# A change to a kernel

A Trainium2 kernel in raw Bass. Each change is traced through the code before it is run; then its result is given, and at the end why.

## The inputs

From the reference program:

~~~python
D_MODEL = 1024
BATCH = 1
SEQ = 512
DEPTH = 1
DEC_BATCH = 8
DEC_SEQ = 8
PAST_LEN = 4096
PAGE_SIZE = 128
N_META = 16
NORM_EPS = 1e-6
CONV_A_DIM = D_MODEL
CONV_A_W = 3
SSD_INNER = 2 * D_MODEL
SSD_HEADDIM = 64
SSD_HEADS = SSD_INNER // SSD_HEADDIM
SSD_STATE = 128
SSD_GROUPS = 4
SSD_HPG = SSD_HEADS // SSD_GROUPS
SSD_CONV_W = 4
SSD_CONV_DIM = SSD_INNER + 2 * SSD_GROUPS * SSD_STATE
SSD_CHUNK = 128
IN_DIM = 3 * CONV_A_DIM + SSD_INNER + SSD_CONV_DIM + SSD_HEADS + 2 * D_MODEL
PEER_HEADS = 8
N_KEYS = 128
N_EXPERTS = N_KEYS * N_KEYS
PEER_TOPK = 16
PEER_QDIM = 256
PEER_HALF = PEER_QDIM // 2
PEER_BLOCK = 256
kernel_name = 'hybrid_shortconv_ssd_peer_step'
_drawn_inputs = setup_inputs
def setup_inputs(seed: int = 0) -> dict:
    key = jax.random.key(seed)
    ks = jax.random.split(key, 32)
    f32 = jnp.float32
    nrm = lambda k, shape, scale: jax.random.normal(k, shape, f32) * scale
    dt_init = jnp.exp(jax.random.uniform(ks[10], (DEPTH, SSD_HEADS), f32, math.log(1e-3), math.log(1e-1)))
    return {
        'x_prompt': nrm(ks[0], (BATCH, SEQ, D_MODEL), 1.0),
        'x_sample': nrm(ks[1], (DEC_BATCH, DEC_SEQ, D_MODEL), 1.0),
        'state_conv_a': nrm(ks[2], (DEPTH, DEC_BATCH, CONV_A_W - 1, CONV_A_DIM), 1.0),
        'state_conv_ssd': nrm(ks[3], (DEPTH, DEC_BATCH, SSD_CONV_W - 1, SSD_CONV_DIM), 1.0),
        'state_ssm': nrm(ks[4], (DEPTH, DEC_BATCH, SSD_HEADS, SSD_HEADDIM, SSD_STATE), 0.1),
        'meta_tokens': nrm(ks[5], (N_META, D_MODEL), 1.0),
        'norm_mix_w': 1.0 + nrm(ks[6], (DEPTH, D_MODEL), 0.02),
        'w_in': nrm(ks[7], (DEPTH, D_MODEL, IN_DIM), D_MODEL ** -0.5),
        'conv_a_w': nrm(ks[8], (DEPTH, CONV_A_W, CONV_A_DIM), CONV_A_W ** -0.5),
        'w_a_out': nrm(ks[9], (DEPTH, CONV_A_DIM, D_MODEL), CONV_A_DIM ** -0.5),
        'ssd_conv_w': nrm(ks[11], (DEPTH, SSD_CONV_W, SSD_CONV_DIM), SSD_CONV_W ** -0.5),
        'ssd_conv_b': nrm(ks[12], (DEPTH, SSD_CONV_DIM), 0.01),
        'ssd_dt_bias': dt_init + jnp.log(-jnp.expm1(-dt_init)),
        'ssd_a_log': jnp.log(jax.random.uniform(ks[13], (DEPTH, SSD_HEADS), f32, 1.0, 16.0)),
        'ssd_d': 1.0 + nrm(ks[14], (DEPTH, SSD_HEADS), 0.1),
        'ssd_norm_w': 1.0 + nrm(ks[15], (DEPTH, SSD_INNER), 0.02),
        'w_ssd_out': nrm(ks[16], (DEPTH, SSD_INNER, D_MODEL), SSD_INNER ** -0.5),
        'w_o': nrm(ks[17], (DEPTH, D_MODEL, D_MODEL), D_MODEL ** -0.5),
        'norm_ffn_w': 1.0 + nrm(ks[18], (DEPTH, D_MODEL), 0.02),
        'peer_w_q': nrm(ks[19], (DEPTH, D_MODEL, PEER_HEADS * PEER_QDIM), D_MODEL ** -0.5),
        'peer_sub_keys': nrm(ks[20], (DEPTH, PEER_HEADS, 2, N_KEYS, PEER_HALF), PEER_HALF ** -0.5),
        'peer_u': nrm(ks[21], (DEPTH, N_EXPERTS, D_MODEL), D_MODEL ** -0.5),
        'peer_v': nrm(ks[22], (DEPTH, N_EXPERTS, D_MODEL), PEER_HEADS ** -0.5),
        'norm_final_w': 1.0 + nrm(ks[23], (D_MODEL,), 0.02),
    }
def setup_inputs(seed=0):
    import zlib
    import numpy as np
    out = dict(_drawn_inputs(seed))
    spreads = {}
    factors = {'ssd_conv_b': 3.666, 'ssd_norm_w': 8.775, 'norm_final_w': 24.361, 'norm_ffn_w': 12.853}
    for name, (base, spread) in spreads.items():
        noise = np.random.default_rng([zlib.crc32(name.encode()), seed]).standard_normal(out[name].shape)
        drawn = base * np.exp(spread * noise) if base else spread * noise
        out[name] = __import__('jax').numpy.asarray(drawn.astype(out[name].dtype))
    for name, factor in factors.items():
        out[name] = (out[name] * factor).astype(out[name].dtype)
    return out
~~~

## The kernel

This version passes the check below. Parts that the changes do not touch are left out, as marked.

~~~python
from contextlib import ExitStack
import concourse.bass as bass
from concourse import mybir
ALU = mybir.AluOpType
ACT = mybir.ActivationFunctionType
AX = mybir.AxisListType
F32 = mybir.dt.float32
F32R = mybir.dt.float32r
BF16 = mybir.dt.bfloat16
U32 = mybir.dt.uint32
P = 128
D = 1024
KT = D // P
N_META, SEQ = 16, 512
DEC_B, DEC_L = 8, 8
TP = N_META + SEQ
TS = DEC_B * DEC_L
T = TP + TS
HF = T // 2
HP = TP - HF
TK = T - N_META
HK = TK // 2
EPS = 1e-6
HEADS, HEADDIM, STATE = 32, 64, 128
GROUPS, HPG = 4, 8
GW = HPG * HEADDIM
XT = 2 * D // P
CT = XT + 2 * GROUPS
HA, HS = 2, 3
LA = HA + TP + DEC_B * (HA + DEC_L)
LS = HS + TP + DEC_B * (HS + DEC_L)
# ... lines 32 to 47 stand in the diff
U_DT = 0
U_PRE = U_DT + N_DT
# ... lines 50 to 55 left out
U_WQ = U_WO + N_WO
U_PEER = U_WQ + N_WQ
UNITS = U_PEER + 2 * NKEYS
PARKED = [*range(U_PRE, U_XBC), *range(U_PARK, U_GA)]
L_WO = U_SO + KT
L_SHIFT = U_WO - L_WO
TURN0 = 4
# ... lines 63 to 73 stand in the diff
        def at(name, off, shape, dt=F32):
            n = 4
            for s in shape[1:]:
                n *= s
            assert base + off + n <= end, (name, off + n, end - base)
            return nc.alloc_sbuf_tensor_at(name, shape, dt, offset=base + off)
        def sem(name):
            return ctx.enter_context(nc.semaphore(name))
        TW = 4 * T
        LSB, LAB = ((4 * w + 31) // 32 * 32 for w in (LS, LA))
        def stack(start):
            pos = [start]
            def put(name, shape, dt=F32):
                n = 4
                for s in shape[1:]:
                    n *= s
                r = at(name, pos[0], shape, dt)
                pos[0] += (n + 31) // 32 * 32
                return r
            return put, pos
        const, pos = stack(0)
        ident = const("ident", [P, P])
# ... lines 96 to 99 left out
        iota = const("iota", [P, P])
        ones_r = const("ones", [P, P], F32R)
        ones = ones_r[:].bitcast(F32)
# ... lines 103 to 108 stand in the diff
        news = const("news", [P, CT, 1 + DEC_B, HS])
        R_HT = pos[0]
        R_RING = R_HT + 2 * KT * TW
        R_XS = R_RING + (RAW + 4) * 4 * D
        R1 = R_XS + XT * TW
        R_TMP = R1 + 2 * KT * TW
        R_X = R_TMP + 18400
        R_MA = R_X + KT * TW
# ... lines 117 to 120 left out
        g_hi = at("g_hi", R_HT, [P, KT, TK], F32R)
        g_lo = at("g_lo", R_HT + KT * TW, [P, KT, TK], F32R)
        raw = at("raw", R_RING, [P, RAW, D])
        w_hi = at("w_hi", R_RING + RAW * 4 * D, [P, 2, D], F32R)
        w_lo = at("w_lo", R_RING + (RAW + 2) * 4 * D, [P, 2, D], F32R)
# ... lines 126 to 168 left out
        zb = [at(f"zb{i}", R_X + 4 * i * TW, [P, 4, TK]) for i in range(2)]
        n_lo = at("n_lo", R_HT, [P, XT, T], F32R)
        sqg = [at(f"sqg{i}", R_HT + (XT - 4 + i) * TW, [P, TK]) for i in range(4)]
        mt = [at(f"mt{i}", R_TMP + i * TW, [P, TK]) for i in range(2)]
# ... lines 173 to 179 stand in the diff
        top = tk("top", [P, 2 * PH, TOPK])
        topi = tk("topi", [P, 2 * PH, TOPK], U32)
        topf = tk("topf", [P, 2 * PH, TOPK])
        best = tk("best", [P, PH, TOPK])
        besti = tk("besti", [P, PH * TOPK], U32)
        bsel = tk("bsel", [P, 2, PH * TOPK], U32)
# ... lines 186 to 204 stand in the diff
        acck = [ps[:, 0:2, 0:HK], ps[:, 2:4, 0:HK]]
        ssp = ps[:, 4:6, 0:HF]
# ... lines 207 to 212 stand in the diff
        s_whi = sem("weights_hi")
        s_w = sem("weights_split")
        s_unit = sem("unit_used")
        s_accf = [sem("acc0_read"), sem("acc1_read")]
# ... lines 217 to 233 left out
        s_h = sem("normed_split")
# ... lines 235 to 275 left out
        s_sc = sem("scores_ready")
        s_scs = sem("scores_copied")
        s_be = sem("softmax_shifted")
        s_bx = sem("softmax_exp")
        s_pk = sem("picks_ready")
        s_pkT = sem("picks_turned")
        s_pks = sem("picks_copied")
# ... lines 283 to 293 stand in the diff
        s_x2 = sem("x_after_experts")
        s_yo = sem("y_ready")
        s_yd = [sem("y_stored0"), sem("y_stored1")]
        s_out = sem("states_stored")
        block = ctx.enter_context(nc.Block())
        def halves(a):
            return a.rearrange("p (a t) -> p a t", a=2)
# ... lines 301 to 304 left out
        def kept(a):
            return a[:, N_META:]
# ... lines 307 to 336 left out
        def _(pool):
            chain = [0]
            def link(ins):
                chain[0] += 1
                ins.then_inc(s_pc, 1)
                pool.wait_ge(s_pc, chain[0])
# ... lines 343 to 362 left out
            def split_unit(r, s, landed, used, hi_done):
                pool.wait_ge(ld[r], landed)
                if used is not None:
                    pool.wait_ge(s_unit, used)
                pool.sem_inc(s_wbeg, 1)
                pool.tensor_scalar(w_hi[:, s, :], raw[:, r, :], 1.0, 1.0, ALU.mult, ALU.mult).then_inc(s_whi, 1)
                pool.wait_ge(s_whi, hi_done)
                pool.tensor_tensor(w_lo[:, s, :], raw[:, r, :], w_hi[:, s, :].bitcast(F32), ALU.subtract)\
# ... lines 371 to 381 stand in the diff
            def unit(n, L, mov_hi, mov_lo, k0=0, start=True, stop=True, slot=None, par=None,
                     ks=(0, KT)):
                s = n % 2 if slot is None else slot
                par = L % 2 if par is None else par
                all_tokens = n is not None and n < U_GA and n not in PARKED[N_A:]
                a, w_ = (acc[par], HF) if all_tokens else (acck[par], HK)
                t0 = 0 if all_tokens or mov_hi.shape[2] == TK else N_META
                for k in range(*ks):
                    wh, wl = (w[:, s, k * P:(k + 1) * P] for w in (w_hi, w_lo))
                    for i, (w, m) in enumerate(((wh, mov_hi), (wh, mov_lo), (wl, mov_hi))):
                        for h in range(2):
                            last = mm(a[:, h, :], w, m[:, k0 + k, t0 + h * w_:t0 + (h + 1) * w_],
                                      start=start and k == 0 and i == 0, stop=stop and k == KT - 1 and i == 2)
                if ks[1] == KT:
                    last.then_inc(s_unit, 1)
            def part(n, k0, k1, mov=(h_hi, h_lo), L=None):
                L = n if L is None else L
                if k0 == 0:
                    if L >= 2:
                        pe.wait_ge(s_accf[L % 2], L // 2)
                    pe.wait_ge(s_w, n + 1)
# ... lines 403 to 578 left out
            two_tiles(U_WQ, U_WQ - L_SHIFT, (g_hi, g_lo), KT)
            for j in range(2, N_WQ):
                tile(U_WQ + j, U_WQ - L_SHIFT + j, g_hi, g_lo)
# ... lines 582 to 648 stand in the diff
        @block.scalar
        def _(act):
            chain = [0]
            def link(ins):
                chain[0] += 1
                ins.then_inc(s_ac, 1)
                act.wait_ge(s_ac, chain[0])
            def square(i, src):
# ... lines 657 to 663 left out
                act.activation(squares_of(i), src, ACT.Square).then_inc(s_sq, 1)
# ... lines 665 to 816 left out
            act.wait_ge(s_unit, U_AO)
# ... lines 818 to 820 left out
            for g in range(GROUPS):
                for j in range(4 * g, 4 * g + 4):
# ... lines 823 to 827 left out
                    act.activation(kept(n_hi[:, j, :]), hf[j % 2][:, 0:TK], ACT.Copy).then_inc(s_nhi, 1)
            for j in range(KT):
                act.wait_ge(s_mf, j + 1)
                act.activation(m_hi[:, j, :], ma[:, j, :], ACT.Copy).then_inc(s_mhi, 1)
            act.dma_start(x[:], xT).then_inc(s_xr, 16)
            for k in range(KT):
                act.wait_ge(s_x1, k + 1)
                square(KT + XT + k, kept(x[:, k, :]))
            deviation(1 + GROUPS)
# ... lines 837 to 906 stand in the diff
                act.dma_start(gbuf[:, hb].rearrange("p b i t -> p b (i t)"),
                              gate_dram[bass.ds(g * 2 + hb, 1)].rearrange("a p b i -> (a p) b i"))\
                    .then_inc(s_gl[hb], 16)
# ... lines 910 to 919 stand in the diff
                        hi_part(0, u, 0)
                if i in (2, 4):
                    act.wait_ge(s_p, 2 * i)
# ... lines 923 to 940 stand in the diff
            deviation(2 + GROUPS)
# ... lines 942 to 944 left out
            act.wait_ge(s_out, 48)
# ... lines 946 to 948 left out
        def _(dve):
            chain = [0]
            def link(ins):
                chain[0] += 1
                ins.then_inc(s_dc, 1)
                dve.wait_ge(s_dc, chain[0])
# ... lines 955 to 1133 left out
            for i in range(KT):
# ... lines 1135 to 1138 left out
                C, X, B = (cxb[i % 2][:, a, :] for a in range(3))
# ... lines 1140 to 1183 left out
            for j in range(KT):
                L = U_SO + j
# ... lines 1186 to 1192 left out
                tt_(m_lo[:, j, :], ma[:, j, :], m_hi[:, j, :].bitcast(F32), ALU.subtract).then_inc(s_m, 1)
            dve.wait_ge(s_xr, 16)
            def add_squares(r, k):
                a = KT * (r - GROUPS - 1) + k
                dve.wait_ge(s_sq, KT + XT + a + 1)
                if k == 1:
                    tt_(sqa[:, 0:TK], squares_of(0)[:, 0:TK], squares_of(1)[:, 0:TK], ALU.add).then_inc(s_sqa, 2)
                else:
                    dve.wait_ge(s_sqa, a)
                    tt_(sqa[:, 0:TK], sqa[:, 0:TK], squares_of(k % 2)[:, 0:TK], ALU.add).then_inc(s_sqa, 1)
            for j in range(KT):
                L = L_WO + j
                dve.wait_ge(s_unit, U_WO + j + 1)
                xj = halves(kept(x[:, j, :]))
                link(tt_(xj, xj, acck[L % 2], ALU.add))
                dve.sem_inc(s_accf[L % 2], 1)
                dve.sem_inc(s_x1, 1)
                if j >= 2:
                    add_squares(1 + GROUPS, j - 1)
            add_squares(1 + GROUPS, KT - 1)
# ... lines 1213 to 1306 stand in the diff
                        dve.wait_ge(s_al[u // 4], g * 16 + 16)
# ... lines 1308 to 1329 stand in the diff
                    add_squares(2 + GROUPS, u - 1)
            add_squares(2 + GROUPS, KT - 1)
            rsqrt(2 + GROUPS, 1.0 / D, KT + XT + 2)
# ... lines 1333 to 1338 left out
def inputs_of(x_prompt, x_sample, state_conv_a, state_conv_ssd, state_ssm, meta_tokens, norm_mix_w, w_in,
# ... lines 1340 to 1342 left out
    A = lambda a: np.asarray(a)
    tokens = np.concatenate([A(meta_tokens), A(x_prompt)[0], A(x_sample).reshape(TS, D)], 0)
    xT = np.ascontiguousarray(tokens.reshape(T, KT, P).transpose(2, 1, 0))
# ... lines 1346 to 1352 left out
    units = np.empty((UNITS, P, D), wi.dtype)
# ... lines 1354 to 1369 left out
    keys = np.ascontiguousarray(A(peer_sub_keys)[0].transpose(3, 0, 1, 2).reshape(P, 2 * PH, NKEYS))
    colp = lambda a: A(a).reshape(-1, P).T
    cols = np.ascontiguousarray(np.concatenate([
        colp(norm_mix_w), colp(norm_ffn_w), colp(norm_final_w),
        A(conv_a_w)[0].reshape(3, KT, P).transpose(2, 1, 0).reshape(P, 3 * KT),
        A(ssd_conv_w)[0].reshape(4, CT, P).transpose(2, 1, 0).reshape(P, 4 * CT),
        colp(ssd_conv_b), colp(ssd_norm_w), colp(np.repeat(A(ssd_d)[0], HEADDIM))], 1))
    heads = np.ascontiguousarray(np.stack([A(ssd_dt_bias)[0], A(ssd_a_log)[0]], 1))
# ... lines 1378 to 1384 stand in the diff
    import numpy as np
    y = yT.transpose(2, 1, 0).reshape(TK, D)
    conv = lambda a: np.ascontiguousarray(a.transpose(2, 3, 1, 0)).reshape(1, 1 + DEC_B, a.shape[3], -1)
# ... lines 1388 to 1405 left out
~~~

## The check

Each version is built for the chip and then run in the instruction-level simulator with its race detector on. The run must end, and the outputs must be finite and agree with the reference within bounds. A version can fail by a data race, a semaphore race, a deadlock, NaN or inf, wrong values, a read of memory that it has not written, or a refusal by the build. The simulator fills memory that was never written with NaN and refuses most reads of bytes that still belong to an earlier tile.

## Change 1, to the kernel above

~~~diff
--- before.py
+++ after.py
@@ -32,16 +32,25 @@
 CHUNKS = [(0, N_META)] + [(N_META + P * c, P) for c in range(SEQ // P)] + [(TP, TS)]
 NC = len(CHUNKS)
 PH, NKEYS, TOPK = 8, 128, 16
-TT = [(t, min(P, TK - t)) for t in range(0, TK, P)]
+NS = TS
+ND = TK - NS
+TT = [(ND, PH // 2)] + [(t, PH) for t in range(0, ND, P)]
 TB = 16
-NB = TK // TB
+NB = ND // TB
 GI = 8
 NG = NKEYS // GI
 LOWEST = -3.0e38
 NT = 8
 NQ = T // NT
-M_TOP = 8 * len(TT) + 4
+UT = [6, 12, 12, 12, 12]
+M_TILE = [sum(UT[:j]) for j in range(len(UT) + 1)]
+M_TOP = M_TILE[-1]
 M_GATE = M_TOP + 2 * NB
+HS_ = 4
+UG = 4
+N_PICK = PH // 2 * TOPK
+N_DOT0 = 12
+V_AT = (0, 2, 4, 6, 7)
 N_DT, N_XBC, N_A, N_Z, N_GB, N_GA, N_AO, N_SO, N_WO, N_WQ = 1, CT, 3 * KT, XT, KT, KT, KT, 2 * KT, KT, 2 * KT
 N_PARK = N_A + N_Z + N_GB
 N_PRE = 4
@@ -63,11 +72,27 @@
 RAW = 4
 COLS = dict(mix=0, ffn=8, fin=16, ca=24, cs=48, cb=144, sn=168, dd=184)
 NCOLS = 200
-def trunk(nc, xT, units, keys, cols, heads, hist_a, hist_s, ssm_in,
+def dots_of(b):
+    return range(N_DOT0 + 2 * b, min(N_DOT0 + 2 * b + 2, N_PICK))
+def sums_at(g, u):
+    if u not in V_AT:
+        return None
+    j = g * len(V_AT) + V_AT.index(u)
+    return j if j < N_PICK else None
+def gathers_after(m):
+    if m < M_TOP:
+        return range((m - 10) // 3, (m - 10) // 3 + UG) if m in (10, 22, 34, 46) else ()
+    if m < M_GATE - 12:
+        j = N_DOT0 + UG + m - M_TOP - 2
+        return (j,) if N_DOT0 + UG <= j < N_PICK + UG else ()
+    g, u = divmod(m - NKEYS + GI - 2, GI)
+    j = sums_at(g, u) if g >= 0 else None
+    return (j + N_PICK + UG,) if j is not None and j + UG < N_PICK else ()
+def trunk(nc, xT, units, keys, cols, heads, hist_a, hist_s, ssm_in, rows_u, rows_v,
           yT, new_a, new_s, ssm_p, ssm_s):
     gate_dram = nc.dram_tensor("gate_scratch", [2 * NG, P, NB, GI // 2 * TB], F32).ap()
     spill = nc.dram_tensor("parked_tiles", [N_PARK, P, T], F32).ap()
-    act_dram = nc.dram_tensor("activation_scratch", [NKEYS, P, TK], F32).ap()
+    act_dram = nc.dram_tensor("activation_scratch", [NKEYS, P, ND], F32).ap()
     base = ((nc.sbuf_base + 63) // 64) * 64
     end = nc.sbuf_usable_end
     with ExitStack() as ctx:
@@ -103,6 +128,7 @@
         fold = const("fold", [2 * HEADS, HEADS])
         col = const("col", [P, NCOLS])
         hd = const("hd", [HEADS, 4])
+        A_HIST = pos[0]
         hista = const("hista", [P, KT, DEC_B, HA])
         hists = const("hists", [P, CT, DEC_B, HS])
         newa = const("newa", [P, KT, 1 + DEC_B, HA])
@@ -173,7 +199,6 @@
         q = at("q", R_XS, [P, 2 * PH, TK])
         tk, tpos = stack(R1)
         sc = tk("sc", [P, 2 * PH, NKEYS])
-        sc2 = tk("sc2", [P, 2 * PH, NKEYS])
         cand = tk("cand", [P, PH, TOPK * TOPK])
         cand2 = tk("cand2", [P, PH, TOPK * TOPK])
         key_sb = tk("key_sb", [P, 2 * PH, NKEYS])
@@ -186,19 +211,33 @@
         bself = tk("bself", [P, 2, PH * TOPK])
         sm = tk("sm", [P, 2, PH])
         pick = tk("pick", [P, 3, PH * TOPK])
-        pickT = at("pickT", R_MA, [P, 3, TK])
-        oh_g = at("oh_g", R_XS, [P, 2, 3, TB, P], BF16)
-        oh_2 = at("oh_2", R_XS + 12 * TB * P, [P, 2, TB, P], BF16)
-        wpart = at("wpart", R_MA + 5 * TW, [P, 3, TK])
-        wb = tk("wb", [P, 3, P], BF16)
-        assert tpos[0] <= R_X
-        iota_b = at("iota_b", R_XS + 16 * TB * P, [P, P], BF16)
-        gt = at("gt", R_TMP, [P, 2, NKEYS, TB])
-        ge = [at(f"ge{i}", R_MA + 3 * TW + i * TW, [P, TK]) for i in range(2)]
-        p_hi = [at("p_hi0", R1, [P, GI, TK], F32R), at("p_hi1", R_HT, [P, GI, TK], F32R)]
-        p_lo = [at("p_lo0", R1 + GI * TW, [P, GI, TK], F32R), at("p_lo1", R_HT + GI * TW, [P, GI, TK], F32R)]
-        abuf = at("abuf", R_XS, [P, 2, GI // 2, TK])
-        gbuf = at("gbuf", R_XS + GI * TW, [P, 2, NB, GI // 2, TB])
+        R_GT = R1 + 2 * GI * ND * 4
+        R_UG = R_GT + 4 * NKEYS * TB
+        assert tpos[0] <= R_UG and R_UG + 3 * 4 * D <= R_X
+        late, lpos = stack(A_HIST)
+        e_hi0 = late("e_hi0", [P, D], F32R)
+        eid = late("eid", [P, N_PICK], U32)
+        pick0 = late("pick0", [P, N_PICK])
+        dots = late("dots", [P, N_PICK])
+        coef = late("coef", [P, N_PICK])
+        pairs = late("pairs", [P, NS])
+        assert lpos[0] <= R_HT
+        mid, mpos = stack(R_MA)
+        pickT = mid("pickT", [P, 3, ND])
+        ge = [mid(f"ge{i}", [P, ND]) for i in range(2)]
+        e_hi1 = mid("e_hi1", [P, D], F32R)
+        ug = [at(f"ug{i}", R_UG + i * 4 * D, [P, D]) for i in range(UG - 1)] + [mid("ug3", [P, D])]
+        g_pair = at("g_pair", R_UG, [P, KT, 2, NS])
+        osb = at("osb", R_UG, [P, D])
+        e_hi = [e_hi0[:], e_hi1[:], w_hi[:, 1, :], w_hi[:, 0, :]]
+        oh_g = at("oh_g", R_XS, [P, 2, TB, P])
+        oh_2 = at("oh_2", R_XS + 8 * TB * P, [P, 2, TB, P])
+        gt = at("gt", R_GT, [P, NKEYS, TB])
+        p_hi = [at("p_hi0", R1, [P, GI, ND], F32R), at("p_hi1", R_HT, [P, GI, ND], F32R)]
+        p_lo = [at("p_lo0", R1 + 4 * GI * ND, [P, GI, ND], F32R),
+                at("p_lo1", R_HT + 4 * GI * ND, [P, GI, ND], F32R)]
+        abuf = at("abuf", R_XS, [P, 2, GI // 2, ND])
+        gbuf = at("gbuf", R_XS + 4 * GI * ND, [P, 2, NB, GI // 2, TB])
         yo = [at(f"yo{i}", R_XS + i * TW, [P, TK]) for i in range(2)]
         ps = ctx.enter_context(nc.psum_tensor("ps", [P, 8, 512], F32))
         acc = [ps[:, 0:2, 0:HF], ps[:, 2:4, 0:HF]]
@@ -207,6 +246,10 @@
         inv = ps[:, 6:8, 0:HF]
         turned = ps[0:NQ, 7, 400:400 + NT]
         S3, S0, S1, S2 = (ps[:, 4 + i, :] for i in range(4))
+        accp = [ps[:, i, 0:ND] for i in range(2)]
+        h_rows = ps[:, 2:4, :]
+        acc_rows = ps[:, 4:6, :]
+        turned_rows = ps[:, 2, 0:KT * NS]
         pair_banks = [ps[:, 6:8, :], ps[:, 4:6, :]]
         ld = [sem(f"unit_loaded{i}") for i in range(RAW)]
         s_wbeg = sem("split_begun")
@@ -283,11 +326,21 @@
         s_oh = sem("one_hots_ready")
         s_gm = sem("gates_built")
         s_gt = sem("gates_copied")
-        s_gs = [sem("gates_stored0"), sem("gates_stored1")]
+        s_gs = sem("gates_stored")
         s_gl = [sem("gates_loaded0"), sem("gates_loaded1")]
         s_al = [sem("activations_loaded0"), sem("activations_loaded1")]
         s_as = [sem("activations_stored0"), sem("activations_stored1")]
         s_scf = sem("scores_read")
+        s_ehi = sem("expert_weights_hi")
+        s_gp = sem("sample_columns_ready")
+        s_hr = sem("sample_rows_ready")
+        s_eid = sem("expert_ids_ready")
+        s_ug = [sem(f"rows_gathered{i}") for i in range(UG)]
+        s_ud = sem("rows_read")
+        s_act = sem("dots_activated")
+        s_osb = sem("sample_outputs_copied")
+        s_ot = sem("sample_outputs_turned")
+        s_xs = sem("sample_outputs_added")
         s_pm = sem("expert_gated")
         s_phi = sem("expert_hi")
         s_p = sem("expert_split")
@@ -371,11 +424,28 @@
                     .then_inc(s_w, 1)
             for n in range(RAW):
                 split_unit(n, n % 2, 16, n - 1 if n >= 2 else None, n + 1)
-            with pool.Fori(1, UNITS // RAW) as i:
+            with pool.Fori(1, U_PEER // RAW) as i:
                 for r in range(RAW):
                     split_unit(r, r % 2, i * 16 + 16, i * RAW + r - 1, i * RAW + r + 1)
-            for n in range(UNITS // RAW * RAW, UNITS):
+            for n in range(U_PEER // RAW * RAW, U_PEER):
                 split_unit(n % RAW, n % 2, 16 * (n // RAW + 1), n - 1, n + 1)
+            def gather(j):
+                if j >= UG:
+                    pool.wait_ge(s_ud, j - UG + 1)
+                table, k = (rows_u, j) if j < N_PICK else (rows_v, j - N_PICK)
+                pool.indirect_dma_start(
+                    out=ug[j % UG][:], out_offset=None, in_=table,
+                    in_offset=bass.IndirectOffsetOnAxis(ap=eid[:, k:k + 1], axis=0)).then_inc(s_ug[j % UG], 16)
+            for m in range(2 * NKEYS):
+                n = U_PEER + m
+                pool.wait_ge(s_ehi, m + 1)
+                pool.wait_ge(s_unit, n - 1)
+                pool.tensor_tensor(w_lo[:, n % 2, :], raw[:, n % RAW, :], e_hi[m % HS_].bitcast(F32), ALU.subtract)\
+                    .then_inc(s_w, 1)
+                if m == 10:
+                    pool.wait_ge(s_eid, 1)
+                for j in gathers_after(m):
+                    gather(j)
         @block.tensor
         def _(pe):
             mm = pe.matmul
@@ -582,67 +652,85 @@
             pe.wait_ge(s_q, N_WQ)
             pe.wait_ge(s_key, 16)
             L0 = U_PEER - L_SHIFT
-            def unit_pair(m, half, mov):
-                for b in range(2):
-                    par = (L0 + b) % 2
-                    pe.wait_ge(s_w, U_PEER + b + 1 + m)
-                    pe.wait_ge(s_accf[par], (L0 + b) // 2 + half)
-                    unit(None, None, mov[0], mov[1], slot=(U_PEER + b) % 2, par=par)
-            def scores(tt):
-                t0, n = TT[tt]
+            def expert_unit(m, c, half, mov, t0):
+                par = (L0 + c) % 2
+                pe.wait_ge(s_w, U_PEER + 1 + m)
+                pe.wait_ge(s_accf[par], half)
+                hi, lo = e_hi[c], w_lo[:, (U_PEER + c) % 2, :]
+                for k in range(KT):
+                    for i, (w, x_) in enumerate(((hi, mov[0]), (hi, mov[1]), (lo, mov[0]))):
+                        last = mm(accp[par], w[:, k * P:(k + 1) * P], x_[:, k, t0:t0 + ND],
+                                  start=k == 0 and i == 0, stop=k == KT - 1 and i == 2)
+                last.then_inc(s_unit, 1)
+            def activations(m):
+                expert_unit(m, m % HS_, (L0 + m) // 2, (g_hi, g_lo), 0)
+            def scores(j):
+                t0, heads = TT[j]
                 for i in range(2 * PH):
-                    last = mm(ps[0:n, 4 + i // 4, i % 4 * P:(i % 4 + 1) * P], q[:, i, t0:t0 + n],
+                    r, p0, n = i, 0, P
+                    if heads < PH:
+                        r, p0, n = i % (2 * heads), i // (2 * heads) * NS, NS
+                    last = mm(ps[p0:p0 + n, 4 + r // 4, r % 4 * P:(r % 4 + 1) * P], q[:, i, t0:t0 + n],
                               key_sb[:, i, :], start=True, stop=True)
                 last.then_inc(s_sc, 1)
-            h_all = (g_hi, g_lo)
+            pe.wait_ge(s_gp, 1)
+            for k in range(KT):
+                last = pe.transpose(h_rows[:, k // 4, k % 4 * P:(k % 4 + 1) * P],
+                                    g_pair[:, k].rearrange("p a t -> p (a t)"), ident[:])
+            last.then_inc(s_hr, 1)
             scores(0)
-            for tt, (t0, n) in enumerate(TT):
-                unit_pair(8 * tt, 4 * tt, h_all)
-                if tt + 1 < len(TT):
-                    pe.wait_ge(s_scs, tt + 1)
-                    if tt:
-                        pe.wait_ge(s_pks, tt)
-                    scores(tt + 1)
-                with pe.Fori(0, 3) as j:
-                    unit_pair(j * 2 + (8 * tt + 2), j + (4 * tt + 1), h_all)
-                if tt + 1 < len(TT):
-                    pe.wait_ge(s_scs, tt + 2)
-                else:
-                    unit_pair(M_TOP - 4, M_TOP // 2 - 2, h_all)
-                pe.wait_ge(s_pk, tt + 1)
-                for i in range(3):
-                    last = pe.transpose(S0[:, i * P:i * P + n], pick[0:n, i, :], ident[0:n, 0:n])
-                last.then_inc(s_pkT, 1)
+            for j in range(len(TT)):
+                for m in range(M_TILE[j], M_TILE[j + 1]):
+                    if m == M_TILE[j] + 2 and j + 1 < len(TT):
+                        pe.wait_ge(s_scs, j + 1)
+                        if j > 1:
+                            pe.wait_ge(s_pks, j - 1)
+                        scores(j + 1)
+                    activations(m)
+                if j:
+                    if j + 1 < len(TT):
+                        pe.wait_ge(s_scs, j + 2)
+                    pe.wait_ge(s_pk, j + 1)
+                    for i in range(3):
+                        last = pe.transpose(S0[:, i * P:(i + 1) * P], pick[:, i, :], ident[:])
+                    last.then_inc(s_pkT, 1)
             def gates(b, par, first):
                 pe.wait_ge(s_oh, b + 1)
                 if not first:
                     pe.wait_ge(s_gt, b)
                 for j in range(TB):
-                    for i in range(3):
-                        last = mm(ps[:, 4 + j // 4, j % 4 * P:(j % 4 + 1) * P], oh_g[:, par, i, j, :],
-                                  oh_2[:, par, j, :], start=i == 0, stop=i == 2)
+                    last = mm(ps[:, 4 + j // 4, j % 4 * P:(j % 4 + 1) * P], oh_g[:, par, j, :], oh_2[:, par, j, :],
+                              start=True, stop=True)
                 last.then_inc(s_gm, 1)
-            unit_pair(M_TOP - 2, M_TOP // 2 - 1, h_all)
-            pe.wait_ge(s_pks, len(TT))
+            pe.wait_ge(s_pks, len(TT) - 1)
             for b in range(2):
                 gates(b, b, b == 0)
-                unit_pair(M_TOP + 2 * b, M_TOP // 2 + b, h_all)
+                for c in range(2):
+                    activations(M_TOP + 2 * b + c)
             with pe.Fori(1, NB // 2) as i:
                 for par in range(2):
                     gates(i * 2 + par, par, False)
-                    unit_pair(i * 4 + (M_TOP + 2 * par), i * 2 + (M_TOP // 2 + par), h_all)
-            for b in range(NB // 2 * 2, NB):
-                gates(b, b % 2, False)
-                unit_pair(M_TOP + 2 * b, M_TOP // 2 + b, h_all)
-            with pe.Fori(0, (NKEYS - M_GATE) // 2) as j:
-                unit_pair(j * 2 + M_GATE, j + M_GATE // 2, h_all)
+                    for c in range(2 * par, 2 * par + 2):
+                        expert_unit(i * 4 + (M_TOP + c), (M_TOP + c) % HS_, i * 2 + (L0 + M_TOP + c) // 2,
+                                    (g_hi, g_lo), 0)
+            for m in range(M_GATE, NKEYS):
+                activations(m)
             def outputs(g, par):
-                with pe.Fori(0, KT // 2) as j:
+                with pe.Fori(0, KT // HS_) as j:
                     pe.wait_ge(s_p, g * GI + GI)
-                    unit_pair(g * KT + j * 2 + NKEYS, g * (KT // 2) + j + NKEYS // 2, (p_hi[par], p_lo[par]))
-            with pe.Fori(0, NG // 2) as i:
+                    for c in range(HS_):
+                        expert_unit(g * KT + j * HS_ + (NKEYS + c), c, g * (KT // 2) + j * 2 + (L0 + NKEYS + c) // 2,
+                                    (p_hi[par], p_lo[par]), 0)
+            with pe.Fori(0, NG // 2 - 1) as i:
                 for par in range(2):
                     outputs(i * 2 + par, par)
+            pe.wait_ge(s_osb, 1)
+            for k in range(KT):
+                last = mm(turned_rows[:, k * NS:(k + 1) * NS], osb[:, k * P:(k + 1) * P], pairs[:],
+                          start=True, stop=True)
+            last.then_inc(s_ot, 1)
+            for par in range(2):
+                outputs(NG - 2 + par, par)
             added_squares(2 + GROUPS)
             turn(2 + GROUPS)
             spread_out(2 + GROUPS)
@@ -837,70 +925,85 @@
             hi_parts(1, g_hi)
             act.wait_ge(s_h, 2 * KT)
             act.dma_start(key_sb[:], keys).then_inc(s_key, 16)
+            def expert_hi(m, i=None, quads=1):
+                n = U_PEER + m
+                step = 0 if i is None else i * (4 * quads)
+                act.wait_ge(ld[n % RAW], 16 * (n // RAW + 1) + (step * 4 if i is not None else 0))
+                act.wait_ge(s_unit, n - HS_ + 1 + step)
+                act.activation(e_hi[m % HS_], raw[:, n % RAW, :], ACT.Copy).then_inc(s_ehi, 1)
             for j in range(N_WQ):
                 n, L = U_WQ + j, U_WQ - L_SHIFT + j
                 act.wait_ge(s_unit, n + 1)
                 link(act.activation(halves(q[:, j, :]), acck[L % 2], ACT.Copy))
                 act.sem_inc(s_accf[L % 2], 1)
                 act.sem_inc(s_q, 1)
+                if j == N_WQ - HS_:
+                    act.wait_ge(s_out, 48)
+                if j >= N_WQ - HS_:
+                    expert_hi(j - (N_WQ - HS_))
             L0 = U_PEER - L_SHIFT
             def gelu(m, half, b, first=False):
                 par = (L0 + b) % 2
                 if not first:
                     act.wait_ge(s_as[b], half * 16)
                 act.wait_ge(s_unit, U_PEER + 1 + m)
-                act.activation(halves(ge[b][:]), acck[par], ACT.Gelu).then_inc(s_accf[par], 1)
+                act.activation(ge[b][:], accp[par], ACT.Gelu).then_inc(s_accf[par], 1)
                 act.wait_ge(s_accf[par], (L0 + b) // 2 + 1 + half)
                 act.dma_start(act_dram[bass.ds(m, 1)].rearrange("a p t -> (a p) t"), ge[b][:])\
                     .then_inc(s_as[b], 16)
-            def scores_out(tt):
-                n = TT[tt][1]
-                act.wait_ge(s_sc, tt + 1)
-                if tt:
-                    act.wait_ge(s_scf, tt)
-                act.activation(sc[0:n].rearrange("p (a b) k -> p a (b k)", a=4), ps[0:n, 4:8, :], ACT.Copy)\
-                    .then_inc(s_scs, 1)
+            def activated(m):
+                gelu(m, m // 2, m % 2, m < 2)
+                expert_hi(m + HS_)
+            def scores_out(j):
+                nb = TT[j][1] // 2
+                act.wait_ge(s_sc, j + 1)
+                if j:
+                    act.wait_ge(s_scf, j)
+                act.activation(sc[:, 0:4 * nb].rearrange("p (a b) k -> p a (b k)", a=nb), ps[:, 4:4 + nb, :],
+                               ACT.Copy).then_inc(s_scs, 1)
             scores_out(0)
-            for tt, (t0, n) in enumerate(TT):
-                for m in range(8 * tt, 8 * tt + 8 if tt + 1 < len(TT) else M_TOP - 2):
-                    if m == 8 * tt + 3 and tt + 1 < len(TT):
-                        scores_out(tt + 1)
-                    if m == 8 * tt + 5:
-                        act.wait_ge(s_be, tt + 1)
-                        act.activation(best[0:n], best[0:n], ACT.Exp).then_inc(s_bx, 1)
-                    gelu(m, m // 2, m % 2, m < 2)
-                act.wait_ge(s_pkT, tt + 1)
-                act.activation(pickT[:, :, t0:t0 + n],
-                               S0[:, 0:3 * P].rearrange("p (a t) -> p a t", a=3)[:, :, 0:n], ACT.Copy)\
-                    .then_inc(s_pks, 1)
-            for m in range(M_TOP - 2, M_TOP):
-                gelu(m, m // 2, m % 2)
-            def gates_out(b, par, stored):
+            for j in range(len(TT)):
+                m0, n = M_TILE[j], UT[j]
+                heads = TT[j][1]
+                for m in range(m0, m0 + n):
+                    if m == m0 + n // 2 and j + 1 < len(TT):
+                        scores_out(j + 1)
+                    if m == m0 + 3 * n // 4 + 1:
+                        act.wait_ge(s_be, j + 1)
+                        act.activation(best[:, 0:heads], best[:, 0:heads], ACT.Exp).then_inc(s_bx, 1)
+                    activated(m)
+                if j:
+                    act.wait_ge(s_pkT, j)
+                    act.activation(pickT[:, :, TT[j][0]:TT[j][0] + P],
+                                   S0[:, 0:3 * P].rearrange("p (a t) -> p a t", a=3), ACT.Copy).then_inc(s_pks, 1)
+            def gates_out(b, stored):
                 act.wait_ge(s_gm, b + 1)
                 if stored is not None:
-                    act.wait_ge(s_gs[par], stored)
-                act.activation(gt[:, par].rearrange("p i t -> p t i"),
+                    act.wait_ge(s_gs, stored)
+                act.activation(gt[:].rearrange("p i t -> p t i"),
                                ps[:, 4:8, :].rearrange("p a (t i) -> p (a t) i", i=P),
                                ACT.Copy).then_inc(s_gt, 1)
                 act.wait_ge(s_gt, b + 1)
                 act.dma_start(gate_dram[:, :, bass.ds(b, 1)].rearrange("g p a i -> p g (a i)"),
-                              gt[:, par].rearrange("p (g i) t -> p g (i t)", g=2 * NG))\
-                    .then_inc(s_gs[par], 16)
+                              gt[:].rearrange("p (g i) t -> p g (i t)", g=2 * NG)).then_inc(s_gs, 16)
             for b in range(2):
-                gates_out(b, b, None)
+                gates_out(b, 16 * b if b else None)
                 for c in range(2):
-                    gelu(M_TOP + 2 * b + c, M_TOP // 2 + b, c)
-            with act.Fori(1, NB // 2) as i:
+                    activated(M_TOP + 2 * b + c)
+            with act.Fori(1, NB // 2 - 2) as i:
                 for par in range(2):
-                    gates_out(i * 2 + par, par, i * 16)
+                    gates_out(i * 2 + par, i * 32 + par * 16)
                     for c in range(2):
-                        gelu(i * 4 + (M_TOP + 2 * par + c), i * 2 + (M_TOP // 2 + par), c)
-            for b in range(NB // 2 * 2, NB):
-                gates_out(b, b % 2, 16 * (b // 2))
+                        m = M_TOP + 2 * par + c
+                        gelu(i * 4 + m, i * 2 + m // 2, c)
+                        expert_hi(m + HS_, i)
+            for b in range(NB - 4, NB):
+                gates_out(b, 16 * b)
+                if b == NB - 4:
+                    act.wait_ge(s_ud, N_PICK)
+                    act.activation(dots[:], dots[:], ACT.Gelu).then_inc(s_act, 1)
                 for c in range(2):
-                    gelu(M_TOP + 2 * b + c, M_TOP // 2 + b, c)
-            act.wait_ge(s_gs[0], 16 * ((NB + 1) // 2))
-            act.wait_ge(s_gs[1], 16 * (NB // 2))
+                    activated(M_TOP + 2 * b + c)
             def load_half(g, hb):
                 act.dma_start(abuf[:, hb], act_dram[bass.ds(g * GI + hb * (GI // 2), GI // 2)]
                               .rearrange("m p t -> p m t")).then_inc(s_al[hb], 16)
@@ -910,10 +1013,12 @@
             def hi_part(g, u, par):
                 act.wait_ge(s_pm, g * GI + u + 1)
                 act.activation(p_hi[par][:, u, :], abuf[:, u // 4, u % 4, :], ACT.Copy).then_inc(s_phi, 1)
-            for hb in range(2):
-                load_half(0, hb)
             for m in range(M_GATE, NKEYS):
-                gelu(m, m // 2, m % 2)
+                activated(m)
+                if m == M_GATE:
+                    act.wait_ge(s_gs, 16 * NB)
+                    for hb in range(2):
+                        load_half(0, hb)
                 i = m - M_GATE - 4
                 if 0 <= i < GI // 2:
                     for u in (2 * i, 2 * i + 1):
@@ -923,18 +1028,25 @@
                     load_half(1, i // 2 - 1)
             for b in range(2):
                 act.wait_ge(s_as[b], 16 * NKEYS // 2)
-            def group(g, par, load):
+            def group(g, par, load, i=None):
+                g0 = par if i is not None else g
                 for u in range(GI):
                     hi_part(g, u, par)
+                    expert_hi(NKEYS + (g0 - 1) * GI + u + HS_, i, 4)
                     if load and u % 4 == 3:
                         act.wait_ge(s_p, g * GI + u + 1)
                         load_half(g + 1, u // 4)
             group(1, 1, True)
             with act.Fori(1, NG // 2 - 1) as i:
-                group(i * 2, 0, True)
-                group(i * 2 + 1, 1, True)
+                group(i * 2, 0, True, i)
+                group(i * 2 + 1, 1, True, i)
+            act.wait_ge(s_ud, 2 * N_PICK)
+            act.activation(osb[:].rearrange("p (a t) -> p a t", a=2), acc_rows, ACT.Copy).then_inc(s_osb, 1)
             group(NG - 2, 0, True)
             group(NG - 1, 1, False)
+            for m in range(2 * NKEYS - HS_, 2 * NKEYS):
+                expert_hi(m)
+            act.wait_ge(s_xs, 1)
             for k in range(KT):
                 act.wait_ge(s_x2, GI * (NG - 1) + k + 1)
                 square(2 * KT + XT + k, kept(x[:, k, :]))
@@ -1213,94 +1325,121 @@
             rsqrt(1 + GROUPS, 1.0 / D, KT + XT + 1)
             dve.wait_ge(s_inv, 2 + GROUPS)
             normed(1, "ffn", g_lo, g_hi)
-            def top16(vals, idx, src, src2, rows):
+            sample_cols = (g_hi[:, :, ND:].bitcast(F32), g_lo[:, :, ND:].bitcast(F32))
+            dve.wait_ge(s_h, 2 * KT)
+            tt_(g_pair[:], *(a.unsqueeze(2).to_broadcast([P, KT, 2, NS]) for a in sample_cols), ALU.add)\
+                .then_inc(s_gp, 1)
+            dve.wait_ge(s_out, 48)
+            tt_(pairs[:], ident[:, 0:NS], ident[:, NS:2 * NS], ALU.add)
+            def top16(vals, idx, src, rows):
                 for i in range(rows):
                     last = dve.max(vals[:, i, 0:8], src[:, i, :])
                 link(last)
                 for i in range(rows):
                     dve.max_index(idx[:, i, 0:8], vals[:, i, 0:8], src[:, i, :])
-                    last = dve.match_replace(src2[:, i, :], vals[:, i, 0:8], src[:, i, :], LOWEST)
+                    last = dve.match_replace(src[:, i, :], vals[:, i, 0:8], src[:, i, :], LOWEST)
                 link(last)
                 for i in range(rows):
-                    last = dve.max(vals[:, i, 8:16], src2[:, i, :])
+                    last = dve.max(vals[:, i, 8:16], src[:, i, :])
                 link(last)
                 for i in range(rows):
-                    last = dve.max_index(idx[:, i, 8:16], vals[:, i, 8:16], src2[:, i, :])
+                    last = dve.max_index(idx[:, i, 8:16], vals[:, i, 8:16], src[:, i, :])
                 link(last)
-            def weight_parts(tt):
-                t0, n = TT[tt]
-                w = pickT[:, 2, t0:t0 + n]
-                dve.wait_ge(s_pks, tt + 1)
-                for i in range(3):
-                    b, f = wb[:, i, 0:n], wpart[:, i, t0:t0 + n]
-                    link(dve.tensor_copy(b, w))
-                    link(dve.tensor_copy(f, b))
-                    if i < 2:
-                        link(tt_(w, w, f, ALU.subtract))
-            for tt, (t0, n) in enumerate(TT):
-                dve.wait_ge(s_scs, tt + 1)
-                top16(top[0:n], topi[0:n], sc[0:n], sc2[0:n], 2 * PH)
+            def row_dot(j):
+                dve.wait_ge(s_ug[j % UG], 16 * (j // UG + 1))
+                rows = ug[j % UG][:].rearrange("p (a t) -> p a t", a=2)
+                dve.tensor_tensor_reduce(rows, rows, h_rows, 1.0, 0.0, ALU.mult, ALU.add, dots[:, j:j + 1])\
+                    .then_inc(s_ud, 1)
+            def row_sum(k):
+                j = N_PICK + k
+                dve.wait_ge(s_ug[j % UG], 16 * (j // UG + 1))
+                rows = ug[j % UG][:].rearrange("p (a t) -> p a t", a=2)
+                if k:
+                    dve.wait_ge(s_ud, j)
+                    stt(acc_rows, rows, coef[:, k:k + 1], acc_rows, ALU.mult, ALU.add).then_inc(s_ud, 1)
+                else:
+                    ts_(acc_rows, rows, coef[:, 0:1], None, ALU.mult).then_inc(s_ud, 1)
+            for j, (t0, heads) in enumerate(TT):
+                rows, np_ = 2 * heads, heads * TOPK
+                dve.wait_ge(s_scs, j + 1)
+                top16(top, topi, sc, rows)
                 dve.sem_inc(s_scf, 1)
-                if tt:
-                    weight_parts(tt - 1)
-                pair = top[0:n].rearrange("p (h i) k -> p h i k", i=2)
-                shape = [n, PH, TOPK, TOPK]
-                link(tt_(cand[0:n].rearrange("p h (j k) -> p h j k", j=TOPK),
+                pair = top[:, 0:rows].rearrange("p (h i) k -> p h i k", i=2)
+                shape = [P, heads, TOPK, TOPK]
+                link(tt_(cand[:, 0:heads].rearrange("p h (j k) -> p h j k", j=TOPK),
                          pair[:, :, 0, :].unsqueeze(3).to_broadcast(shape),
                          pair[:, :, 1, :].unsqueeze(2).to_broadcast(shape), ALU.add))
-                top16(best[0:n], besti[0:n].rearrange("p (h k) -> p h k", h=PH), cand[0:n], cand2[0:n], PH)
-                link(dve.tensor_copy(sm[0:n, 0, :], best[0:n, :, 0]))
-                tt_(best[0:n], best[0:n], sm[0:n, 0, :].unsqueeze(2).to_broadcast([n, PH, TOPK]),
+                top16(best, besti[:].rearrange("p (h k) -> p h k", h=PH), cand, heads)
+                link(dve.tensor_copy(sm[:, 0, 0:heads], best[:, 0:heads, 0]))
+                tt_(best[:, 0:heads], best[:, 0:heads], sm[:, 0, 0:heads].unsqueeze(2).to_broadcast([P, heads, TOPK]),
                     ALU.subtract).then_inc(s_be, 1)
-                ts_(bsel[0:n, 0, :], besti[0:n], 4, None, ALU.logical_shift_right)
-                ts_(bsel[0:n, 1, :], besti[0:n], 15, None, ALU.bitwise_and)
-                link(dve.tensor_copy(topf[0:n], topi[0:n]))
-                link(dve.tensor_copy(bself[0:n], bsel[0:n]))
-                keyf = topf[0:n].rearrange("p (h i) k -> p h i k", i=2)
+                ts_(bsel[:, 0, 0:np_], besti[:, 0:np_], 4, None, ALU.logical_shift_right)
+                ts_(bsel[:, 1, 0:np_], besti[:, 0:np_], 15, None, ALU.bitwise_and)
+                link(dve.tensor_copy(topf[:, 0:rows], topi[:, 0:rows]))
+                link(dve.tensor_copy(bself[:, :, 0:np_], bsel[:, :, 0:np_]))
+                keyf = topf[:, 0:rows].rearrange("p (h i) k -> p h i k", i=2)
                 for i, eq in enumerate((cand, cand2)):
-                    e3 = eq[0:n].rearrange("p h (k j) -> p (h k) j", j=TOPK)
-                    tt_(e3, bself[0:n, i, :].unsqueeze(2).to_broadcast([n, PH * TOPK, TOPK]),
-                        iota[0:n, 0:TOPK].unsqueeze(1).to_broadcast([n, PH * TOPK, TOPK]), ALU.is_equal)\
+                    e3 = eq[:, 0:heads].rearrange("p h (k j) -> p (h k) j", j=TOPK)
+                    tt_(e3, bself[:, i, 0:np_].unsqueeze(2).to_broadcast([P, np_, TOPK]),
+                        iota[:, 0:TOPK].unsqueeze(1).to_broadcast([P, np_, TOPK]), ALU.is_equal)\
                         .then_inc(s_dc, 1)
                     chain[0] += 1
                 dve.wait_ge(s_dc, chain[0])
                 for i, eq in enumerate((cand, cand2)):
-                    e4 = eq[0:n].rearrange("p h (k j) -> p h k j", j=TOPK)
+                    e4 = eq[:, 0:heads].rearrange("p h (k j) -> p h k j", j=TOPK)
                     tt_(e4, e4, keyf[:, :, i, :].unsqueeze(2).to_broadcast(shape), ALU.mult).then_inc(s_dc, 1)
                     chain[0] += 1
                 dve.wait_ge(s_dc, chain[0])
-                if tt:
-                    dve.wait_ge(s_pkT, tt)
+                if j > 1:
+                    dve.wait_ge(s_pkT, j - 1)
                 for i, eq in enumerate((cand, cand2)):
-                    dve.tensor_reduce(pick[0:n, i, :], eq[0:n].rearrange("p h (k j) -> p (h k) j", j=TOPK),
-                                      AX.X, ALU.add)
-                dve.wait_ge(s_bx, tt + 1)
-                link(dve.tensor_reduce(sm[0:n, 0, :], best[0:n], AX.X, ALU.add))
-                link(dve.reciprocal(sm[0:n, 1, :], sm[0:n, 0, :]))
-                tt_(pick[0:n, 2, :].rearrange("p (h k) -> p h k", h=PH), best[0:n],
-                    sm[0:n, 1, :].unsqueeze(2).to_broadcast([n, PH, TOPK]), ALU.mult).then_inc(s_pk, 1)
-            def one_hots(b, par, first, t):
-                if not first:
+                    last = dve.tensor_reduce(pick[:, i, 0:np_],
+                                             eq[:, 0:heads].rearrange("p h (k j) -> p (h k) j", j=TOPK), AX.X, ALU.add)
+                dve.wait_ge(s_bx, j + 1)
+                link(dve.tensor_reduce(sm[:, 0, 0:heads], best[:, 0:heads], AX.X, ALU.add))
+                link(dve.reciprocal(sm[:, 1, 0:heads], sm[:, 0, 0:heads]))
+                link(tt_(pick[:, 2, 0:np_].rearrange("p (h k) -> p h k", h=heads), best[:, 0:heads],
+                         sm[:, 1, 0:heads].unsqueeze(2).to_broadcast([P, heads, TOPK]), ALU.mult))
+                dve.sem_inc(s_pk, 1)
+                if j == 0:
+                    dve.tensor_copy(pick0[:], pick[:, 2, 0:np_])
+                    link(stt(coef[:], pick[:, 0, 0:np_], float(NKEYS), pick[:, 1, 0:np_], ALU.mult, ALU.add))
+                    dve.tensor_copy(eid[:], coef[:]).then_inc(s_eid, 1)
+                    dve.wait_ge(s_hr, 1)
+                    dve.wait_ge(s_eid, 1)
+                elif j < 4:
+                    for d in range(UG * (j - 1), UG * j):
+                        row_dot(d)
+            def one_hots(b, par):
+                if b >= 2:
                     dve.wait_ge(s_gm, b - 1)
-                tt_(oh_2[:, par], iota_b[:].unsqueeze(1).to_broadcast([P, TB, P]),
-                    pickT[:, 1, t(0, TB)].unsqueeze(2).to_broadcast([P, TB, P]), ALU.is_equal)
+                t0 = b * TB
+                tt_(oh_2[:, par], iota[:].unsqueeze(1).to_broadcast([P, TB, P]),
+                    pickT[:, 1, t0:t0 + TB].unsqueeze(2).to_broadcast([P, TB, P]), ALU.is_equal)
                 for j in range(TB):
-                    for i in range(3):
-                        last = ts_(oh_g[:, par, i, j, :], iota_b[:], pickT[:, 0, t(j, 1)], wpart[:, i, t(j, 1)],
-                                   ALU.is_equal, ALU.mult)
+                    t = slice(t0 + j, t0 + j + 1)
+                    last = ts_(oh_g[:, par, j, :], iota[:], pickT[:, 0, t], pickT[:, 2, t], ALU.is_equal, ALU.mult)
                 last.then_inc(s_oh, 1)
-            dve.wait_ge(s_pks, len(TT))
-            weight_parts(len(TT) - 1)
-            link(dve.tensor_copy(iota_b[:], iota[:]))
-            for b in range(2):
-                one_hots(b, b, True, lambda j, w: slice(b * TB + j, b * TB + j + w))
-            with dve.Fori(1, NB // 2) as i:
-                for par in range(2):
-                    one_hots(i * 2 + par, par, False, lambda j, w: bass.ds(i * 2 * TB + (par * TB + j), w))
-            for b in range(NB // 2 * 2, NB):
-                one_hots(b, b % 2, False, lambda j, w: slice(b * TB + j, b * TB + j + w))
+            dve.wait_ge(s_pks, len(TT) - 1)
+            one_hots(0, 0)
+            for b in range(NB):
+                if b + 1 < NB:
+                    one_hots(b + 1, (b + 1) % 2)
+                for d in dots_of(b):
+                    row_dot(d)
+            dve.wait_ge(s_act, 1)
+            link(tt_(coef[:], dots[:], pick0[:], ALU.mult))
+            dve.wait_ge(s_gt, NB)
             L0 = U_PEER - L_SHIFT + NKEYS
-            def group(g, par, add):
+            def add_tile(g, u):
+                p_ = (L0 + u) % 2
+                dve.wait_ge(s_unit, g * KT + (U_PEER + NKEYS + u + 1))
+                xu = x[:, u, N_META:N_META + ND]
+                tt_(xu, xu, accp[p_], ALU.add).then_inc(s_x2, 1)
+                dve.wait_ge(s_x2, g * KT + u + 1)
+                dve.sem_inc(s_accf[p_], 1)
+            for g in range(NG):
+                par = g % 2
                 for u in range(GI):
                     a = abuf[:, u // 4, u % 4, :]
                     if u % 4 == 0:
@@ -1308,22 +1447,17 @@
                         dve.wait_ge(s_gl[u // 4], g * 16 + 16)
                     v = a.rearrange("p (n t) -> p n t", t=TB)
                     tt_(v, v, gbuf[:, u // 4, :, u % 4, :], ALU.mult).then_inc(s_pm, 1)
+                    k = sums_at(g, u)
+                    if k is not None:
+                        row_sum(k)
                     dve.wait_ge(s_phi, g * GI + u + 1)
                     tt_(p_lo[par][:, u, :], a, p_hi[par][:, u, :].bitcast(F32), ALU.subtract).then_inc(s_p, 1)
-                    if add:
+                    if g:
                         add_tile(g - 1, u)
-            def add_tile(g, u):
-                p_ = (L0 + u) % 2
-                dve.wait_ge(s_unit, g * KT + (U_PEER + NKEYS + u + 1))
-                xu = halves(kept(x[:, u, :]))
-                tt_(xu, xu, acck[p_], ALU.add).then_inc(s_x2, 1)
-                dve.wait_ge(s_x2, g * KT + u + 1)
-                dve.sem_inc(s_accf[p_], 1)
-            group(0, 0, False)
-            group(1, 1, True)
-            with dve.Fori(1, NG // 2) as i:
-                group(i * 2, 0, True)
-                group(i * 2 + 1, 1, True)
+                    if g == NG - 1 and u == 0:
+                        dve.wait_ge(s_ot, 1)
+                        xk = x[:, :, T - NS:]
+                        tt_(xk, xk, turned_rows.rearrange("p (k t) -> p k t", k=KT), ALU.add).then_inc(s_xs, 1)
             for u in range(KT):
                 add_tile(NG - 1, u)
                 if u >= 2:
@@ -1378,7 +1512,8 @@
     hist = lambda a, n: np.ascontiguousarray(A(a)[0].reshape(DEC_B, -1, n, P).transpose(3, 2, 0, 1))
     ssm = np.ascontiguousarray(A(state_ssm)[0].reshape(DEC_B, GROUPS, GW, STATE).transpose(3, 1, 0, 2))
     return dict(xT=xT, units=units, keys=keys, cols=cols, heads=heads, hist_a=hist(state_conv_a, KT),
-                hist_s=hist(state_conv_ssd, CT), ssm_in=ssm)
+                hist_s=hist(state_conv_ssd, CT), ssm_in=ssm,
+                rows_u=A(peer_u)[0], rows_v=A(peer_v)[0])
 OUTS = dict(yT=(P, KT, TK), new_a=(P, KT, 1 + DEC_B, HA), new_s=(P, CT, 1 + DEC_B, HS),
             ssm_p=(P, GROUPS, GW), ssm_s=(P, GROUPS, DEC_B, GW))
 def outputs_of(yT, new_a, new_s, ssm_p, ssm_s):
~~~

### Trace

1. The diff in order.
   - Constants: NS=64, ND=512, NB=32, a five-entry TT, UT=[6,12,12,12,12], M_TILE=[0,6,18,30,42,54], M_TOP=54, M_GATE=118, N_PICK=64, N_DOT0=12, V_AT.
   - Helpers: `dots_of`, `sums_at`, `gathers_after`. `trunk` gains rows_u and rows_v, and act_dram shrinks to ND.
   - Buffers: sc2, the bf16 parts and one gt half go. `late` is laid over the history tiles and `mid` over R_MA; ug, g_pair and osb come in, with four e_hi slots.
   - PSUM: accp is banks 0 and 1, h_rows banks 2-3, acc_rows banks 4-5, turned_rows bank 2.
   - Semaphores: s_gs becomes single; s_ehi, s_gp, s_hr, s_eid, s_ug[4], s_ud, s_act, s_osb, s_ot and s_xs are new.
   - Pool: the split loop ends at U_PEER, then come the w_lo loop and the gathers.
   - PE: expert_unit, scores in two partition halves, row transposes, single-pass gates, the turn by pairs.
   - Act: expert_hi, gelu, gates_out, group, osb.
   - DVE: in-place top16, row_dot, row_sum, unrolled groups, the addition of sample outputs.

2. Space. The tk stack is sc, cand, cand2, key_sb 4*8192=32768; top, topi, topf 3072; best, besti 1024; bsel, bself 2048; sm 64; pick 1536: 40512 in all. R_UG-R1 = 32768+8192 = 40960, so `tpos[0] <= R_UG` holds. R_UG+12288 gives 53248 against R_X-R1 = 37888+18400 = 56288. `late` needs 4096+5*256=5376, and the four history tiles hold 512+2304+576+2592=5984. `mid` needs 6144+4096+4096+4096=18432, exactly ma's 18432. All fit.

3. e_hi slots. The printed unit counts sum to 129, so U_PEER=129 if no left-out line changes that sum. m=2 writes w_hi slot 1 after `act.wait_ge(s_unit, n - HS_ + 1 + step)`, n=131, value 128: unit 127, the last in slot 1, is done. m=3 waits for 129, which covers unit 128 in slot 0. In the act Fori, i=1, m=54: n=129+58=187, plus step 4 for s_unit and 16 for ld, which is the unit m=62 that reuses slot 2. e_hi0 lies over the histories, and `act.wait_ge(s_out, 48)` precedes it. The issue point of those stores is left out, so that wait cannot be checked further.

4. Does a gather into ug0 overwrite g_pair while PE reads it? Pool waits for s_eid. PE issues the transposes before scores(0), and the Trainium skill's TensorE page states that matmuls complete in program order. s_sc then leads through s_scs and DVE to s_eid, so the reads are over.

5. Scores of tile 0. i=0..7 go to partitions 0-63 of banks 4-5 and i=8..15 to partitions 64-127. Each matmul is a complete group, so a cleared bit loses nothing. Heads 0-3 sit on rows 0-63 and heads 4-7 on rows 64-127, as g_pair's doubled columns and `pairs` expect. For tile 1, `scores(j + 1)` at m=2 waits for s_scs 1; tiles 3 and 4 also wait for s_pks j-1, which protects S0 in bank 5.

6. top16 in place. max_index reads src row i, then match_replace itself reads that same row and rewrites it in place, and the second max follows `link(last)`. s_scf is raised after the last link, so act's next copy into sc is held. This likely closes.

7. gates_out with one gt. b=1 waits for 16 and i=1, par=0 (b=2) waits for 32. The loop runs i=1..13, b=2..27, then 28..31: each waits for exactly 16b, all earlier stores. No wait can be met by a different store.

8. Are the dots fed? At m=10, 22, 34, 46 `gathers_after` gives j=0-3, 4-7, 8-11, 12-15. The waits `s_ud >= j - UG + 1` at m=22 need dots 0-3, taken after tile 1 (m 6..17). After M_TOP, j = 16+m-54-2 = m-40, so m=56 gives j=16 and m=103 gives j=63. dots_of(25) takes 62 and 63. Gather j at m waits for the dot j-4, in dots_of((m-56)/2); gates(b) is issued before unit 54+2b, so this does not lock.

9. Does the list of gathers run without a gap from the u rows into the v rows? v gathers are j=64..127. Second branch: `if m < M_GATE - 12`, that is m < 106. The last trips are m=104, j=64, and m=105, j=65. The bound `j < N_PICK + UG` would admit 66 and 67, but those need m=106 and m=107, which no longer enter this branch.

10. Does the third branch give 66 and 67? `g, u = divmod(m - NKEYS + GI - 2, GI)` is divmod(m-122, 8). m=106 gives g=-2 and m=107 also, so j is None and the result is (). The first g=0 is m=122: sums_at(0,0)=0 returns 0+64+4=68. m=124 (u=2) returns 69, m=126 (u=4) returns 70. Rows 66 and 67 are never gathered.

11. What waits for row 66? DVE in group 0 runs row_sum(0) at u=0 (j=64, slot 0) and row_sum(1) at u=2 (j=65, slot 1). At u=4 row_sum(2) has j=66, slot 2: `dve.wait_ge(s_ug[j % UG], 16 * (j // UG + 1))` asks s_ug[2] for 16*17=272. Gathers issued into slot 2 are j=2,6,...,62, sixteen of them, so s_ug[2] stands at 256.

12. Can another increment fill it? The next slot-2 gather is j=70 at m=126. Before it, `pool.wait_ge(s_ud, j - UG + 1)` asks for 67. s_ud counts 64 dots plus row_sum(0) and row_sum(1): 66. The 67th increment is the row_sum(2) that DVE has not passed. Pool waits for DVE and DVE waits for Pool, on every schedule.

13. Are the two earlier v gathers themselves reachable? j=68 needs s_ud 65 and j=69 needs 66, both supplied by the two sums. Act loads group 0's halves at m=118, which lets DVE reach u=4. Pool stops at m=126 after its split, so w_lo for m=127 is never written, and PE and act then stop too.

14. Other places, briefly. coef serves as expert id scratch before `dve.tensor_copy(eid[:], coef[:])`, is linked, and is rewritten after s_act; this closes. row_dot reads one SBUF and one PSUM tensor, a legal pair for VectorE. acc_rows in banks 4-5 is first written after `dve.wait_ge(s_gt, NB)`, so gates no longer use those banks.

15. Weighing. Steps 2 to 8 leave no earlier certain fault in the printed lines. Steps 9 to 12 give a cycle: gathers 66 and 67 are dropped by the bound 106, DVE waits for s_ug[2] at 272 while Pool holds gather 70 behind s_ud at 67. The forecast is a hang in group 0 of the output phase.

Verdict before the run: it deadlocks (chance of passing: 3 in 100).

### Result

The version deadlocked.

~~~text
DeadlockException: Deadlock detected!
simulate(): machine quiescent with 6 timeline(s) still parked — deadlock:
  Core 0: PL waits for DVE, DVE waits for PL.
  The program has branches, so an instruction said to be still to come may never run.
  Core 0: PL is stuck at I-981 (RegisterMove, just before kernel.py:436): rows_read (Sem206) is 66 and must be >= 67. DVE I-16621 (TensorScalarPtr, kernel.py:1359) would add 1, but comes 1 instruction after I-16620, where DVE is stuck; 61 more instructions would add to it.
  Core 0: DVE is stuck at I-16620 (EventSemaphore, just before kernel.py:1359): rows_gathered2 (Sem204) is 256 and must be >= 272. PL I-982 (DMACopy, kernel.py:436) would add 16, but comes 1 instruction after I-981, where PL is stuck; 14 more instructions would add to it.
  Core 0: SP is stuck at I-17819 (FusedRegOps, just before kernel.py:382): weights_split (Sem106) is 256 and must be >= 257. PL I-985 (TensorTensor, kernel.py:443) would add 1, but comes 3 instructions after I-981, where PL is stuck; 128 more instructions would add to it.
  Core 0: ACT is stuck at I-13273 (Activation, kernel.py:1015): expert_gated (Sem211) is 5 and must be >= 6. DVE I-16624 (TensorTensor, kernel.py:1449) would add 1, but comes 3 instructions after I-16620, where DVE is stuck; 122 more instructions would add to it.
  Core 0: PE is stuck at I-10965 (EventSemaphore, just before kernel.py:662): weights_split (Sem106) is 256 and must be >= 257. PL I-985 (TensorTensor, kernel.py:443) would add 1, but comes 3 instructions after I-981, where PL is stuck; 128 more instructions would add to it.
~~~

## Trying a fix

Steps 9 to 12 already found this. DVE's rows_gathered2 of 256 against 272 is the missing gather 66; PL's rows_read of 66 against 67 is gather 70 behind the same sum. The second branch must last until m=107, which also restores gather 67.

~~~diff
--- before.py
+++ after.py
@@ -83,5 +83,5 @@
     if m < M_TOP:
         return range((m - 10) // 3, (m - 10) // 3 + UG) if m in (10, 22, 34, 46) else ()
-    if m < M_GATE - 12:
+    if m < M_GATE:
         j = N_DOT0 + UG + m - M_TOP - 2
         return (j,) if N_DOT0 + UG <= j < N_PICK + UG else ()
~~~

m=106 and m=107 now give gathers 66 and 67, whose waits for 63 and 64 are met by dots 62 and 63; units 108 to 117 give nothing, and unit 122 still starts at 68. The numbers 64 to 127 each occur once. The risk is a second fault in the output phase, which the hang hid: the tail of the sums, osb over ug0, or the final addition. Their printed waits trace through. Chance of passing: 82 in 100.

The patched version passed the check.

The run confirms the cause and the forecast: with 66 and 67 issued, both waits are met and no second fault shows; the patched version was not run on a chip. The patch cures the fault and gives up no part of the change. No further place needs mending: inside the wider branch `j < N_PICK + UG` alone now closes the list, and the third branch still begins at 68.

## Why change 1 failed

The rule comes from the code and the message: a wait for a count on one slot needs every gather that it counts issued ahead of any gather, on the same in-order engine, that waits for the step behind that wait. A gather may wait for an earlier step of the consumer, as gather 66 does for dot 62. The kernel before the change did not take `rows_u` and `rows_v`, so it had no such list of gathers to keep whole.

On a chip the same semaphore counts cannot be met, so the kernel would hang there too (not run).

The trace in hindsight. The forecast before the first run was right, by the right cause, and steps 9 to 12 decided it. Step 13's stop at m=126, leaving m=127 unsplit, matches weights_split 256. For act, step 13 names no wait of its own: the message shows it directly behind DVE, with expert_gated at 5 against 6, and not behind the missing w_lo. Step 3's unit base rested partly on left-out lines, and the issue point of the stores behind s_out was not printed. The patched version passes with all the lines of steps 2 to 8 and 14 unchanged, which supports, in the simulator, what those steps closed.

To carry over. When a schedule of gathers is split over branches of an index, list the items at each branch boundary and check that they run on without a gap, then compare each slot's increments with the first wait past the boundary.
